# A change to a kernel

A Trainium2 kernel in Tile for eight cores. Each change is traced through the code before it is run; then its result is given, and at the end why.

## The inputs

From the reference program:

~~~python
D_MODEL = 2048
BATCH = 1
SEQ = 256
DEPTH = 2
ROPE_THETA = 10000.0
NORM_EPS = 1e-6
RET_HEADS = 8
RET_DK = D_MODEL // 32
RET_DV = D_MODEL // 16
RET_CHUNK = 128
CONV_WIDTH = D_MODEL // 2
CONV_K = 3
DIFF_HEADS = 8
DIFF_HEAD_DIM = D_MODEL // (2 * DIFF_HEADS)
ATTN_BLOCK = 128
FFN_HIDDEN = -(-8 * D_MODEL // (3 * 256)) * 256
RET_QK = RET_HEADS * RET_DK
RET_V = RET_HEADS * RET_DV
HYB_IN = 2 * RET_QK + 2 * RET_V + 3 * CONV_WIDTH
HYB_CAT = RET_V + CONV_WIDTH
DIFF_QKV = 2 * DIFF_HEADS * 2 * DIFF_HEAD_DIM + DIFF_HEADS * 2 * DIFF_HEAD_DIM
DIFF_CAT = DIFF_HEADS * 2 * DIFF_HEAD_DIM
N_EVEN = (DEPTH + 1) // 2
N_ODD = DEPTH // 2
kernel_name = "hybrid_retention_shortconv_diffattn_swiglu"
_drawn_inputs = setup_float32
def setup_float32(seed: int = 0) -> dict:
    key = jax.random.key(0)
    ks = jax.random.split(key, 18)
    nrm = jax.random.normal
    f32 = jnp.float32
    def gain(k, shape):
        return 1.0 + 0.02 * nrm(k, shape, f32)
    return {
        "x": nrm(ks[0], (BATCH, SEQ, D_MODEL), f32),
        "norm_mix": gain(ks[1], (DEPTH, D_MODEL)),
        "norm_ffn": gain(ks[2], (DEPTH, D_MODEL)),
        "hyb_w_in": nrm(ks[3], (N_EVEN, D_MODEL, HYB_IN), f32) * D_MODEL ** -0.5,
        "hyb_conv_w": nrm(ks[4], (N_EVEN, CONV_K, CONV_WIDTH), f32) * CONV_K ** -0.5,
        "hyb_w_out": nrm(ks[5], (N_EVEN, HYB_CAT, D_MODEL), f32) * HYB_CAT ** -0.5,
        "diff_w_qkv": nrm(ks[6], (N_ODD, D_MODEL, DIFF_QKV), f32) * D_MODEL ** -0.5,
        "diff_q_norm": gain(ks[7], (N_ODD, DIFF_HEAD_DIM)),
        "diff_k_norm": gain(ks[8], (N_ODD, DIFF_HEAD_DIM)),
        "diff_lambda_q1": 0.1 * nrm(ks[9], (N_ODD, DIFF_HEAD_DIM), f32),
        "diff_lambda_k1": 0.1 * nrm(ks[10], (N_ODD, DIFF_HEAD_DIM), f32),
        "diff_lambda_q2": 0.1 * nrm(ks[11], (N_ODD, DIFF_HEAD_DIM), f32),
        "diff_lambda_k2": 0.1 * nrm(ks[12], (N_ODD, DIFF_HEAD_DIM), f32),
        "diff_subln": gain(ks[13], (N_ODD, 2 * DIFF_HEAD_DIM)),
        "diff_w_out": nrm(ks[14], (N_ODD, DIFF_CAT, D_MODEL), f32) * DIFF_CAT ** -0.5,
        "ffn_w_gate": nrm(ks[15], (DEPTH, D_MODEL, FFN_HIDDEN), f32) * D_MODEL ** -0.5,
        "ffn_w_up": nrm(ks[16], (DEPTH, D_MODEL, FFN_HIDDEN), f32) * D_MODEL ** -0.5,
        "ffn_w_down": nrm(ks[17], (DEPTH, FFN_HIDDEN, D_MODEL), f32) * FFN_HIDDEN ** -0.5,
    }
def setup_float32(seed=0):
    import zlib
    import numpy as np
    out = dict(_drawn_inputs(seed))
    spreads = {}
    factors = {'norm_ffn': 3.062,
     'diff_q_norm': 5.393,
     'diff_k_norm': 5.447,
     'diff_lambda_q1': 3.565,
     'diff_subln': 26.984,
     'diff_lambda_q2': 2.738}
    for name, (base, spread) in spreads.items():
        noise = np.random.default_rng([zlib.crc32(name.encode()), seed]).standard_normal(out[name].shape)
        drawn = base * np.exp(spread * noise) if base else spread * noise
        out[name] = __import__('jax').numpy.asarray(drawn.astype(out[name].dtype))
    for name, factor in factors.items():
        out[name] = (out[name] * factor).astype(out[name].dtype)
    return out
def setup_inputs():
    return {k: jnp.asarray(v).astype(jnp.bfloat16) for k, v in setup_float32(0).items()}
~~~

## The kernel

This version passes the check below.

~~~python
import math
import numpy as np
import concourse.bass as bass
from concourse import mybir
BF = mybir.dt.bfloat16
F32 = mybir.dt.float32
H = mybir.dt.float16
AF = mybir.ActivationFunctionType
OP = mybir.AluOpType
ALL = [list(range(8))]
EPS = 1e-6
D = 2048
HID = 704
LAMBDA_INIT = 0.8 - 0.6 * math.exp(-0.3)
def input_shard_spec():
    c8 = ("core_a", "core_b", "hbm")
    return {
        "norm_ffn": (None, c8),
        "hyb_conv_w": (None, None, c8),
        "hyb_w_out": (None, None, c8),
        "diff_w_out": (None, None, c8),
        "ffn_w_gate": (None, None, c8),
        "ffn_w_up": (None, None, c8),
        "ffn_w_down": (None, None, c8),
    }
def _rope(dim):
    inv = 10000.0 ** (-np.arange(0, dim, 2, dtype=np.float32) / dim)
    ang = np.arange(256, dtype=np.float32)[:, None] * inv[None, :]
    return np.cos(ang).T, np.sin(ang).T
def _constants():
    c = {}
    c0, s0 = _rope(64)
    one = np.concatenate([c0, c0], 0)
    ones = np.concatenate([s0, s0], 0)
    k = 64 ** -0.5
    c1, s1 = _rope(128)
    c["tab"] = np.concatenate(
        [
            np.concatenate([one, one * k], 0),
            np.concatenate([ones, ones * k], 0),
        ],
        1,
    )
    c["tab1"] = np.concatenate([np.concatenate([c1, c1], 0), np.concatenate([s1, -s1], 0)], 1)
    rot0 = np.zeros((128, 128), np.float32)
    for b in (0, 64):
        for i in range(32):
            rot0[b + 32 + i, b + i] = -1.0
            rot0[b + i, b + 32 + i] = 1.0
    ident = np.eye(128, dtype=np.float32)
    q = np.arange(128)
    cmask = np.where(q[None, :] <= q[:, None], 0.0, -1e30).astype(np.float32)
    c["mats"] = np.concatenate([ident, rot0, cmask, np.full((128, 128), 1 / 128.0, np.float32),
                                np.full((128, 128), 1 / 256.0, np.float32)], 1)
    dec = np.zeros((8, 128, 256), np.float64)
    for h in range(8):
        lg = math.log(1.0 - 2.0 ** (-5.0 - h))
        dist = (q[None, :] - q[:, None]).astype(np.float64)
        dec[h, :, 0:128] = np.exp(lg * (dist + 128))
        dec[h, :, 128:256] = np.where(dist >= 0, np.exp(lg * np.maximum(dist, 0)), 0.0)
    c["dec"] = dec.astype(np.float32)
    return c
def kernel(tc, ins, outs):
    import ml_dtypes
    nc = tc.nc
    bf = ml_dtypes.bfloat16
    C = _constants()
    tab_d = nc.inline_tensor(C["tab"].astype(np.float32), name="c_tab")
    tab1_d = nc.inline_tensor(C["tab1"].astype(np.float32), name="c_tab1")
    mats_d = nc.inline_tensor(C["mats"].astype(bf), name="c_mats")
    dec_d = nc.inline_tensor(C["dec"].astype(np.float32), name="c_dec")
    idf_d = nc.inline_tensor(np.eye(128, dtype=np.float32), name="c_idf")
    out = outs[0]
    V, S, PE, G = nc.vector, nc.scalar, nc.tensor, nc.gpsimd
    pid = nc.sync.partition_id()
    gpid = nc.gpsimd.partition_id()
    SYNC = mybir.DependencyInfo(mybir.DependencyClass.Sync, mybir.DependencyReason.DATA)
    with (
        tc.sbuf_pool(name="cst", bufs=1) as cst,
        tc.sbuf_pool(name="wgt", bufs=1) as wgt,
        tc.sbuf_pool(name="xch", bufs=1) as xch,
        tc.sbuf_pool(name="wk", bufs=2) as wk,
        tc.psum_pool(name="pa", bufs=6) as pa,
        tc.psum_pool(name="ps", bufs=2) as psm,
    ):
        def acc(name="acc"):
            return pa.tile([128, 512], F32, tag="acc", name=name)
        def sm(name="sm"):
            return psm.tile([128, 512], F32, tag="sm", name=name)
        S.preload_act_table_set("natural_log_exp_and_others")
        epsc = cst.tile([128, 1], F32, name="epsc")
        V.memset(epsc[:], EPS)
        def rsq(o, i, scale=1.0):
            n = i.shape[0]
            S.activation(o, i, AF.Ln, bias=epsc[0:n, :], scale=scale)
            S.activation(o, o, AF.Exp, scale=-0.5)
        def silu(o, t, e):
            S.activation(e, t, AF.Exp, scale=-1.0)
            V.tensor_scalar(e, e, 1.0, None, OP.add)
            V.reciprocal(e, e)
            V.tensor_tensor(o, t, e, OP.mult)
        cat = [xch.tile([128, 8, 2, 128], H, name=f"cat{h}") for h in range(2)]
        xg = [xch.tile([128, 8, 2, 128], H, name=f"xg{h}") for h in range(2)]
        act = [xch.tile([128, 8, 6, 128], H, name=f"act{h}") for h in range(2)]
        act_s = [xch.tile([128, 6, 128], H, name=f"acts{h}") for h in range(2)]
        cat_s = [xch.tile([128, 2, 128], H, name=f"cats{h}") for h in range(2)]
        xg_s = [xch.tile([128, 2, 128], H, name=f"xgs{h}") for h in range(2)]
        st_r = [xch.tile([8, 128], F32, name=f"str{h}") for h in range(2)]
        st_s = [xch.tile([1, 128], F32, name=f"sts{h}") for h in range(2)]
        fin = [cat[h][:].rearrange("p r m t -> p r (m t)").bitcast(BF) for h in range(2)]
        fin_s = [xch.tile([128, 256], BF, name=f"fins{h}") for h in range(2)]
        w_in = wgt.tile([128, 16, 768], BF, name="w_in")
        w_qkv = w_in
        w_o = [wgt.tile([128, 16, 256], BF, name=f"w_o{l}") for l in range(2)]
        w_gu = wgt.tile([128, 16, 2 * HID], BF, name="w_gu")
        w_d = wgt.tile([128, 8, 6, 256], BF, name="w_d")
        hist = []
        def wdma(o, i):
            ins_ = nc.sync.dma_start(out=o, in_=i)
            hist.append(ins_)
            if len(hist) > 3:
                tc.add_manual_dep(ins_.ins, hist[-4].ins.name, SYNC, reason="dma window")
            return ins_
        def load_gu(l):
            up = ins["ffn_w_up"][l].rearrange("(k p) f -> p k f", p=128)
            wdma(w_gu[:, :, 704:768], up[:, :, 640:704])
            for k in range(0, 16, 2):
                wdma(w_gu[:, k:k + 2, 0:704],
                     ins["ffn_w_gate"][l, k * 128:(k + 2) * 128, :].rearrange("(k p) f -> p k f", p=128))
                wdma(w_gu[:, k:k + 2, 768:1408], up[:, k:k + 2, 0:640])
        def load_d(l):
            for r in range(8):
                b = r * HID
                wdma(w_d[:, r, 0:5, :], ins["ffn_w_down"][l, b:b + 640, :].rearrange("(j p) c -> p j c", p=128))
            wdma(w_d[0:64, :, 5, :],
                 ins["ffn_w_down"][l].rearrange("(r h) c -> h r c", r=8)[640:704, :, :])
        def load_o(l):
            for k in range(0, 16, 8):
                wdma(w_o[l][:, k:k + 8, :],
                     ins["hyb_w_out" if l == 0 else "diff_w_out"][0, k * 128:(k + 8) * 128, :].rearrange("(k p) f -> p k f", p=128))
        flat = [act[h][:].rearrange("p r j t -> p (r j t)") for h in range(2)]
        xn = [flat[h][:, 0:D].bitcast(BF) for h in range(2)]
        xs = [flat[h][:, D:2 * D] for h in range(2)]
        wdma(xn[0], ins["x"][0, 0:128, :])
        vecs = cst.tile([33, 128], BF, name="vecs")
        mats = cst.tile([128, 5, 128], BF, name="mats")
        tab = cst.tile([128, 2, 256], F32, name="tab")
        tab1 = cst.tile([128, 2, 256], F32, name="tab1")
        dec = cst.tile([128, 256], F32, name="dec")
        idf = cst.tile([128, 128], F32, name="idf")
        G.dma_start(out=mats[:], in_=mats_d[:, :].rearrange("p (a f) -> p a f", a=5))
        G.dma_start(out=vecs[0:16, :], in_=ins["norm_mix"][0].rearrange("(k p) -> k p", p=128))
        for i, (a, b) in enumerate(((0, 16), (1, 20))):
            G.dma_start(out=vecs[b:b + 2, :], in_=ins["norm_ffn"][a].rearrange("(k p) -> k p", p=128))
        G.dma_start(out=vecs[18:20, :], in_=ins["norm_mix"][1, bass.ds(gpid * 256, 256)].rearrange("(k p) -> k p", p=128))
        G.dma_start(out=vecs[22:25, :], in_=ins["hyb_conv_w"][0])
        G.dma_start(out=vecs[25:26, :], in_=ins["diff_q_norm"][:, :])
        G.dma_start(out=vecs[26:27, :], in_=ins["diff_k_norm"][:, :])
        G.dma_start(out=vecs[27:29, :], in_=ins["diff_subln"][0].rearrange("(k p) -> k p", p=128))
        for i, nm in enumerate(("diff_lambda_q1", "diff_lambda_k1", "diff_lambda_q2", "diff_lambda_k2")):
            G.dma_start(out=vecs[29 + i:30 + i, :], in_=ins[nm][:, :])
        G.dma_start(out=tab[:], in_=tab_d[:, :].rearrange("p (a f) -> p a f", a=2))
        G.dma_start(out=tab1[:], in_=tab1_d[:, :].rearrange("p (a f) -> p a f", a=2))
        G.dma_start(out=dec[:], in_=dec_d[bass.ds(gpid, 1), :, :].rearrange("a p f -> p (a f)"))
        G.dma_start(out=idf[:], in_=idf_d[:, :])
        xown = wk.tile([128, 2, 256], BF, name="xown", bufs=1)
        G.dma_start(out=xown[:], in_=ins["x"][0, :, bass.ds(gpid * 256, 256)].rearrange("(h p) c -> p h c", p=128))
        wi = ins["hyb_w_in"][0]
        wq = ins["diff_w_qkv"][0]
        def win(base, n, dst):
            kk = 16 if n == 64 else 8
            for k in range(0, 16, kk):
                wdma(w_in[:, k:k + kk, dst:dst + n],
                     wi[k * 128:(k + kk) * 128, bass.ds(pid * n + base, n)].rearrange("(k p) f -> p k f", p=128))
        win(0, 64, 0)
        win(512, 64, 64)
        win(1024, 128, 128)
        wdma(xn[1], ins["x"][0, 128:256, :])
        win(4096, 128, 256)
        win(5120, 128, 384)
        win(2048, 128, 512)
        win(3072, 128, 640)
        load_o(0)
        load_gu(0)
        load_d(0)
        idh = cst.tile([128, 128], H, name="idh")
        V.tensor_copy(idh[:], mats[:, 0, :])
        ident, ROT0, cmask, on128, on256 = (mats[:, i, :] for i in range(5))
        C0, S0 = (tab[:, i, :] for i in range(2))
        C1, S1 = (tab1[:, i, :] for i in range(2))
        on8 = cst.tile([8, 128], F32, name="on8")
        V.memset(on8[:], 1.0 / D)
        oncol = cst.tile([128, 1], BF, name="oncol")
        V.memset(oncol[:], 1.0)
        onf = cst.tile([128, 128], F32, name="onf")
        V.memset(onf[:], 1.0)
        uT = cst.tile([128, 258], F32, name="uT")
        V.memset(uT[:, 0:2], 0.0)
        for h in range(2):
            V.memset(act_s[h][64:128, 5, :], 0.0)
        vp = psm.tile([128, 1024], BF, tag="sm", name="vp")
        PE.transpose(vp[:, 0:33], vecs[0:33, :], ident[0:33, 0:33])
        vec = cst.tile([128, 33], F32, name="vec")
        V.tensor_copy(vec[:], vp[:, 0:33])
        g_mix0 = vec[:, 0:16]
        lprod = cst.tile([128, 2], F32, name="lprod")
        V.tensor_tensor(lprod[:, 0:1], vec[:, 29:30], vec[:, 30:31], OP.mult)
        V.tensor_tensor(lprod[:, 1:2], vec[:, 31:32], vec[:, 32:33], OP.mult)
        lps = sm("lps")
        PE.matmul(lps[:, 0:2], lhsT=onf[:], rhs=lprod[:], start=True, stop=True)
        lexp = cst.tile([128, 2], F32, name="lexp")
        S.activation(lexp[:], lps[:, 0:2], AF.Exp)
        nlam = cst.tile([128, 1], F32, name="nlam")
        V.tensor_tensor(nlam[:], lexp[:, 1:2], lexp[:, 0:1], OP.subtract)
        V.tensor_scalar(nlam[:], nlam[:], -LAMBDA_INIT, None, OP.add)
        subg = cst.tile([128, 2], F32, name="subg")
        V.tensor_scalar(subg[:], vec[:, 27:29], 1.0 - LAMBDA_INIT, None, OP.mult)
        xres = [cst.tile([128, 2, 128], F32, name=f"xres{h}") for h in range(2)]
        for h in range(2):
            xp = psm.tile([128, 1024], BF, tag="sm", name="xp")
            for m in range(2):
                PE.transpose(xp[:, m * 128:(m + 1) * 128], xown[:, h, m * 128:(m + 1) * 128], ident)
            V.tensor_copy(xres[h][:], xp[:, 0:256].rearrange("p (m t) -> p m t", m=2))
        with tc.collective(
            replica_groups=ALL, sems=30,
            shared_outs=[t[:] for t in (*cat, *xg, *act, *st_r)],
        ) as cc:
            sems = list(cc.sems)
            def bcast(dst, src, pat):
                sem = sems.pop()
                inc = cc.remote_dma_broadcast_einops(dst, src, remote_sem=sem, repeat=pat)
                cc.wait_inc(sem, inc, acquire=[dst])
            def prep(h):
                sq = flat[h][:, 2 * D:3 * D].bitcast(BF)
                ss = wk.tile([128, 1], F32, tag="t8", bufs=12, name="ssx")
                S.activation(sq, xn[h], AF.Square, accum_out=ss[:])
                rs = wk.tile([128, 1], F32, tag="t8", bufs=12, name="rsx")
                rsq(rs[:], ss[:], 1.0 / D)
                V.tensor_scalar(xs[h], xn[h], rs[:], None, OP.mult)
                for c in range(2):
                    tp = psm.tile([128, 8, 128], H, tag="sm", name="tp")
                    for j in range(8):
                        k = c * 8 + j
                        PE.transpose(tp[:, j, :], xs[h][:, k * 128:(k + 1) * 128], idh[:])
                    V.tensor_tensor(
                        xg[h][:, c * 4:(c + 1) * 4, :, :].rearrange("p r m t -> p (r m) t"), tp[:],
                        g_mix0[:, c * 8:(c + 1) * 8].unsqueeze(2).to_broadcast([128, 8, 128]), OP.mult)
            def kt(buf, k):
                return buf[:, k // 2, k % 2, :]
            kr0 = cst.tile([64, 256], H, name="kr0")
            v0 = [cst.tile([128, 128], H, name=f"v0_{h}") for h in range(2)]
            def stage_a0(h):
                t0 = h * 128
                p_qk = acc("p_qk")
                for k in range(16):
                    PE.matmul(p_qk[:, 0:128], lhsT=w_in[:, k, 0:128], rhs=kt(xg[h], k), start=k == 0, stop=k == 15)
                p_v = acc("p_v")
                for k in range(16):
                    PE.matmul(p_v[:, 0:128], lhsT=kt(xg[h], k), rhs=w_in[:, k, 128:256], start=k == 0, stop=k == 15)
                qk = wk.tile([128, 128], H, tag="t256", bufs=8, name="qk")
                S.copy(qk[:], p_qk[:, 0:128])
                S.copy(v0[h][:], p_v[:, 0:128])
                p_r = sm("p_r")
                PE.matmul(p_r[:, 0:128], lhsT=ROT0, rhs=qk[:], start=True, stop=True)
                t1 = wk.tile([128, 128], F32, tag="t512", bufs=10, name="t1")
                V.tensor_tensor(t1[:], qk[:], C0[:, t0:t0 + 128], OP.mult)
                t2 = wk.tile([128, 128], F32, tag="t512", bufs=10, name="t2")
                V.tensor_tensor(t2[:], p_r[:, 0:128], S0[:, t0:t0 + 128], OP.mult)
                qr = wk.tile([64, 128], H, tag="t256", bufs=8, name="qr")
                V.tensor_tensor(qr[:], t1[0:64, :], t2[0:64, :], OP.add)
                V.tensor_tensor(kr0[:, t0:t0 + 128], t1[64:128, :], t2[64:128, :], OP.add)
                nb = h + 1
                p_s = sm("p_s")
                for j in range(nb):
                    PE.matmul(p_s[:, j * 128:(j + 1) * 128], lhsT=kr0[:, j * 128:(j + 1) * 128], rhs=qr[:], start=True, stop=True)
                inn = wk.tile([128, 256], H, tag="t512", bufs=10, name="inn")
                V.tensor_tensor(inn[:, 0:nb * 128], p_s[:, 0:nb * 128], dec[:, 256 - nb * 128:256], OP.mult)
                p_cx = acc("p_cx")
                for i in range(2):
                    for k in range(16):
                        PE.matmul(p_cx[:, i * 128:(i + 1) * 128], lhsT=w_in[:, k, 256 + i * 128:384 + i * 128], rhs=kt(xg[h], k),
                                  start=k == 0, stop=k == 15)
                p_o = sm("p_o")
                for j in range(nb):
                    PE.matmul(p_o[:, 0:128], lhsT=v0[j][:], rhs=inn[:, j * 128:(j + 1) * 128], start=j == 0, stop=j == nb - 1)
                sq = wk.tile([128, 128], BF, tag="t256", bufs=8, name="sqo")
                S.activation(sq[:], p_o[:, 0:128], AF.Square)
                o_sb = wk.tile([128, 128], F32, tag="t512", bufs=10, name="o_sb")
                V.tensor_copy(o_sb[:], p_o[:, 0:128])
                p_ss = sm("p_ss")
                PE.matmul(p_ss[:, 0:128], lhsT=on128, rhs=sq[:], start=True, stop=True)
                rr = wk.tile([128, 128], F32, tag="t512", bufs=10, name="rr0")
                rsq(rr[:], p_ss[:, 0:128])
                V.tensor_tensor(o_sb[:], o_sb[:], rr[:], OP.mult)
                ccs = wk.tile([128, 128], F32, tag="t512", bufs=10, name="ccs")
                S.copy(ccs[:], p_cx[:, 0:128])
                V.tensor_tensor(uT[:, 2 + t0:130 + t0], ccs[:], p_cx[:, 128:256], OP.mult)
                y = wk.tile([128, 128], F32, tag="t512", bufs=10, name="y")
                V.tensor_scalar(y[:], uT[:, t0:t0 + 128], vec[:, 22:23], None, OP.mult)
                V.scalar_tensor_tensor(y[:], uT[:, 1 + t0:129 + t0], vec[:, 23:24], y[:], OP.mult, OP.add)
                V.scalar_tensor_tensor(y[:], uT[:, 2 + t0:130 + t0], vec[:, 24:25], y[:], OP.mult, OP.add)
                p_g = acc("p_g")
                for i in range(2):
                    for k in range(16):
                        PE.matmul(p_g[:, i * 128:(i + 1) * 128], lhsT=w_in[:, k, 512 + i * 128:640 + i * 128], rhs=kt(xg[h], k),
                                  start=k == 0, stop=k == 15)
                sg = wk.tile([128, 128], F32, tag="t512", bufs=10, name="sg")
                eg = wk.tile([128, 128], F32, tag="t512", bufs=10, name="eg")
                silu(sg[:], p_g[:, 0:128], eg[:])
                V.tensor_tensor(cat_s[h][:, 1, :], y[:], p_g[:, 128:256], OP.mult)
                V.tensor_tensor(cat_s[h][:, 0, :], o_sb[:], sg[:], OP.mult)
                bcast(cat[h][:], cat_s[h][:], "R p k f -> S p R k f")
            def norm_send(h, psum, gc):
                V.tensor_tensor(xres[h][:], xres[h][:], psum, OP.add)
                sq = wk.tile([128, 2, 128], BF, tag="t512", bufs=10, name="sqn")
                S.activation(sq[:], xres[h][:], AF.Square)
                for m in range(2):
                    V.tensor_scalar(xg_s[h][:, m, :], xres[h][:, m, :], vec[:, gc + m:gc + m + 1], None, OP.mult)
                bcast(xg[h][:], xg_s[h][:], "R p k f -> S p R k f")
                p_st = sm("p_st")
                for m in range(2):
                    PE.matmul(p_st[0:1, 0:128], lhsT=oncol[:], rhs=sq[:, m, :], start=m == 0, stop=m == 1)
                S.copy(st_s[h][:], p_st[0:1, 0:128])
                bcast(st_r[h][:], st_s[h][:], "R p f -> S (R p) f")
            def rstd(h):
                p_b = sm("p_b")
                PE.matmul(p_b[:, 0:128], lhsT=on8[:], rhs=st_r[h][:], start=True, stop=True)
                r = wk.tile([128, 128], F32, tag="t512", bufs=10, name="rstd")
                rsq(r[:], p_b[:, 0:128])
                return r
            def stage_b(l, h):
                p = acc("p_b")
                for m in range(2):
                    n = 0
                    for r in range(8):
                        for kk in range(2):
                            wkt = (r + 8 * kk) if l == 0 else (2 * r + kk)
                            PE.matmul(p[:, m * 128:(m + 1) * 128], lhsT=w_o[l][:, wkt, m * 128:(m + 1) * 128],
                                      rhs=cat[h][:, r, kk, :], start=n == 0, stop=n == 15)
                            n += 1
                norm_send(h, p[:, 0:256].rearrange("p (m t) -> p m t", m=2), 16 if l == 0 else 20)
            def stage_c(l, h):
                pg, pu, px = acc("pg"), acc("pu"), acc("px")
                slots = [(pg, i, i * 128) for i in range(4)] + [(pu, i, 768 + i * 128) for i in range(4)]
                slots += [(px, 0, 512), (px, 1, 640), (px, 2, 1280)]
                for k in range(16):
                    for p, i, w in slots:
                        PE.matmul(p[:, i * 128:(i + 1) * 128], lhsT=w_gu[:, k, w:w + 128], rhs=kt(xg[h], k),
                                  start=k == 0 and i == 0, stop=k == 15, skip_group_check=True)
                r = rstd(h)
                rb = r[:].unsqueeze(1).to_broadcast([128, 4, 128])
                v4 = lambda p: p[:].rearrange("p (a f) -> p a f", a=4)
                tg = wk.tile([128, 4, 128], F32, tag="t2k", bufs=7, name="tg")
                V.tensor_tensor(tg[:], v4(pg), rb, OP.mult)
                sg = wk.tile([128, 4, 128], F32, tag="t2k", bufs=7, name="sgc")
                eg = wk.tile([128, 4, 128], F32, tag="t2k", bufs=7, name="egc")
                silu(sg[:], tg[:], eg[:])
                tu = wk.tile([128, 4, 128], F32, tag="t2k", bufs=7, name="tu")
                V.tensor_tensor(tu[:], v4(pu), rb, OP.mult)
                V.tensor_tensor(act_s[h][:, 0:4, :], sg[:], tu[:], OP.mult)
                bcast(act[h][:, :, 0:4, :], act_s[h][:, 0:4, :], "R p k f -> S p R k f")
                tx = wk.tile([128, 3, 128], F32, tag="t2k", bufs=7, name="tx")
                V.tensor_tensor(tx[:], px[:, 0:384].rearrange("p (a f) -> p a f", a=3), rb[:, 0:3, :], OP.mult)
                sx = wk.tile([128, 2, 128], F32, tag="t1k", bufs=6, name="sx")
                ex = wk.tile([128, 2, 128], F32, tag="t1k", bufs=6, name="ex")
                silu(sx[:], tx[:, 0:2, :], ex[:])
                V.tensor_tensor(act_s[h][:, 4, :], sx[:, 0, :], tx[:, 2, :], OP.mult)
                V.tensor_tensor(act_s[h][0:64, 5, :], sx[0:64, 1, :], tx[64:128, 1, :], OP.mult)
                bcast(act[h][:, :, 4:6, :], act_s[h][:, 4:6, :], "R p k f -> S p R k f")
            dk = [(r, j) for r in range(8) for j in range(4)] + [(r, j) for r in range(8) for j in (4, 5)]
            def stage_d0(h):
                p = acc("p_d")
                for n, (r, j) in enumerate(dk):
                    kp = 64 if j == 5 else 128
                    for m in range(2):
                        PE.matmul(p[:, m * 128:(m + 1) * 128], lhsT=w_d[0:kp, r, j, m * 128:(m + 1) * 128],
                                  rhs=act[h][0:kp, r, j, :], start=n == 0 and m == 0, stop=n == 47, skip_group_check=True)
                norm_send(h, p[:, 0:256].rearrange("p (m t) -> p m t", m=2), 18)
            def stage_d1(h):
                p = acc("p_d1")
                for m in range(2):
                    PE.matmul(p[:, m * 128:(m + 1) * 128], lhsT=xres[h][:, m, :], rhs=idf[:], start=m == 0, stop=False, skip_group_check=True)
                for n, (r, j) in enumerate(dk):
                    kp = 64 if j == 5 else 128
                    PE.matmul(p[:, 0:256], lhsT=act[h][0:kp, r, j, :], rhs=w_d[0:kp, r, j, :],
                              start=False, stop=n == 47, skip_group_check=True)
                V.tensor_copy(fin_s[h][:], p[:, 0:256])
                bcast(fin[h], fin_s[h][:], "R p f -> S p R f")
                nc.sync.dma_start(out=out[0, h * 128:(h + 1) * 128, :].rearrange("p (r c) -> p r c", r=8), in_=fin[h])
            kr1 = cst.tile([128, 2, 256], F32, name="kr1")
            v1 = [cst.tile([128, 256], H, name=f"v1_{h}") for h in range(2)]
            scale = 128 ** -0.5
            def stage_a1(h):
                t0 = h * 128
                p_qk, p_v = acc("p_qk1"), acc("p_v1")
                for k in range(16):
                    for i in range(4):
                        PE.matmul(p_qk[:, i * 128:(i + 1) * 128], lhsT=w_qkv[:, k, i * 128:(i + 1) * 128], rhs=kt(xg[h], k),
                                  start=k == 0 and i == 0, stop=k == 15, skip_group_check=True)
                r = rstd(h)
                q4 = p_qk[:].rearrange("p (a f) -> p a f", a=4)
                rb = r[:].unsqueeze(1).to_broadcast([128, 4, 128])
                t = wk.tile([128, 4, 128], F32, tag="t2k", bufs=7, name="tqk")
                V.tensor_tensor(t[:], q4, rb, OP.mult)
                sq = wk.tile([128, 4, 128], BF, tag="t1k", bufs=6, name="sqk")
                S.activation(sq[:], t[:], AF.Square)
                qg = wk.tile([128, 4, 128], F32, tag="t2k", bufs=7, name="qg")
                V.tensor_scalar(qg[:, 0:2, :], t[:, 0:2, :], vec[:, 25:26], None, OP.mult)
                V.tensor_scalar(qg[:, 2:4, :], t[:, 2:4, :], vec[:, 26:27], None, OP.mult)
                for k in range(16):
                    PE.matmul(p_v[:, 0:256], lhsT=kt(xg[h], k), rhs=w_qkv[:, k, 512:768], start=k == 0, stop=k == 15)
                p_rc = sm("p_rc")
                PE.matmul(p_rc[:, 0:1], lhsT=st_r[h][:], rhs=on8[:, 0:1], start=True, stop=True)
                rc = wk.tile([128, 1], F32, tag="t8", bufs=12, name="rc")
                rsq(rc[:], p_rc[:, 0:1])
                S.activation(v1[h][:], p_v[:, 0:256], AF.Copy, scale=rc[:])
                p_ss = sm("p_ss1")
                PE.matmul(p_ss[:], lhsT=on128, rhs=sq[:].rearrange("p a f -> p (a f)"), start=True, stop=True)
                rr = wk.tile([128, 4, 128], F32, tag="t2k", bufs=7, name="rr1")
                rsq(rr[:], p_ss[:].rearrange("p (a f) -> p a f", a=4))
                cb = C1[:, t0:t0 + 128].unsqueeze(1).to_broadcast([128, 4, 128])
                sb = S1[:, t0:t0 + 128].unsqueeze(1).to_broadcast([128, 4, 128])
                u1 = wk.tile([128, 4, 128], F32, tag="t2k", bufs=7, name="u1")
                V.tensor_tensor(u1[:], qg[:], cb, OP.mult)
                u2 = wk.tile([128, 4, 128], F32, tag="t2k", bufs=7, name="u2")
                V.tensor_tensor(u2[0:64], qg[64:128], sb[64:128], OP.mult)
                V.tensor_tensor(u2[64:128], qg[0:64], sb[0:64], OP.mult)
                V.tensor_tensor(u1[:], u1[:], u2[:], OP.add)
                qr = wk.tile([128, 2, 128], F32, tag="t1k", bufs=6, name="qr1")
                V.tensor_tensor(qr[:], u1[:, 0:2, :], rr[:, 0:2, :], OP.mult)
                V.tensor_tensor(kr1[:, :, t0:t0 + 128], u1[:, 2:4, :], rr[:, 2:4, :], OP.mult)
                nk = (h + 1) * 128
                p_s = acc("p_s1")
                for m in range(2):
                    PE.matmul(p_s[:, m * 256:m * 256 + nk], lhsT=qr[:, m, :], rhs=kr1[:, m, 0:nk], start=m == 0, stop=False, skip_group_check=True)
                for m in range(2):
                    PE.matmul(p_s[:, m * 256 + t0:m * 256 + t0 + 128], lhsT=ident, rhs=cmask, start=False, stop=m == 1, skip_group_check=True)
                ps3 = p_s[:].rearrange("p (m k) -> p m k", m=2)
                mx = wk.tile([128, 2], F32, tag="t8", bufs=12, name="mx")
                V.tensor_reduce(mx[:], ps3[:, :, 0:nk], mybir.AxisListType.X, OP.max)
                nm = wk.tile([128, 2], F32, tag="t8", bufs=12, name="nm")
                V.tensor_scalar(nm[:], mx[:], -scale, None, OP.mult)
                pr = wk.tile([128, 2, 256], F32, tag="t2k", bufs=7, name="pr")
                sums = wk.tile([128, 2], F32, tag="t8", bufs=12, name="sums")
                for m in range(2):
                    S.activation(pr[:, m, 0:nk], ps3[:, m, 0:nk], AF.Exp, bias=nm[:, m:m + 1], scale=scale, accum_out=sums[:, m:m + 1])
                ri = wk.tile([128, 2], F32, tag="t8", bufs=12, name="ri")
                V.reciprocal(ri[:], sums[:])
                V.tensor_tensor(ri[:, 1:2], ri[:, 1:2], nlam[:], OP.mult)
                V.tensor_scalar(pr[:, 1, 0:nk], pr[:, 1, 0:nk], ri[:, 1:2], None, OP.mult)
                w = wk.tile([128, 256], H, tag="t512", bufs=10, name="wat")
                V.scalar_tensor_tensor(w[:, 0:nk], pr[:, 0, 0:nk], ri[:, 0:1], pr[:, 1, 0:nk], OP.mult, OP.add)
                p_t = psm.tile([128, 8, 128], H, tag="sm", name="p_t")
                for j in range(h + 1):
                    PE.transpose(p_t[:, j, :], w[:, j * 128:(j + 1) * 128], idh[:])
                wT = wk.tile([128, 2, 128], H, tag="t512", bufs=10, name="wT")
                S.copy(wT[:, 0:h + 1, :], p_t[:, 0:h + 1, :])
                p_o = sm("p_o1")
                for e in range(2):
                    for j in range(h + 1):
                        PE.matmul(p_o[:, e * 128:(e + 1) * 128], lhsT=v1[j][:, e * 128:(e + 1) * 128], rhs=wT[:, j, :],
                                  start=j == 0, stop=j == h)
                o3 = p_o[:, 0:256].rearrange("p (e f) -> p e f", e=2)
                sqo = wk.tile([128, 2, 128], BF, tag="t512", bufs=10, name="sqo1")
                S.activation(sqo[:], o3, AF.Square)
                p_so = sm("p_so")
                for e in range(2):
                    PE.matmul(p_so[:, 0:128], lhsT=on256, rhs=sqo[:, e, :], start=e == 0, stop=e == 1)
                ro = wk.tile([128, 128], F32, tag="t512", bufs=10, name="ro")
                rsq(ro[:], p_so[:, 0:128])
                for e in range(2):
                    V.scalar_tensor_tensor(cat_s[h][:, e, :], o3[:, e, :], subg[:, e:e + 1], ro[:], OP.mult, OP.mult)
                bcast(cat[h][:], cat_s[h][:], "R p k f -> S p R k f")
            for h in range(2):
                prep(h)
                stage_a0(h)
            for i in range(3):
                for k in range(0, 16, 8):
                    wdma(w_qkv[:, k:k + 8, i * 256:(i + 1) * 256],
                         wq[k * 128:(k + 8) * 128, bass.ds(pid * 256 + 2048 * i, 256)].rearrange("(k p) f -> p k f", p=128))
            load_o(1)
            for h in range(2):
                stage_b(0, h)
            for h in range(2):
                stage_c(0, h)
            load_gu(1)
            for h in range(2):
                stage_d0(h)
            load_d(1)
            for h in range(2):
                stage_a1(h)
            for h in range(2):
                stage_b(1, h)
            for h in range(2):
                stage_c(1, h)
            for h in range(2):
                stage_d1(h)
~~~

## The check

Each version is built for the chip and then run in the instruction-level simulator with its race detector on. The run must end, and the outputs must be finite and agree with the reference within bounds. A version can fail by a data race, a semaphore race, a deadlock, NaN or inf, wrong values, a read of memory that it has not written, or a refusal by the build. The simulator fills memory that was never written with NaN and refuses most reads of bytes that still belong to an earlier tile. Tile gives a tile its slot at its first write; tiles of one tag take their slots in the order in which the code first writes them, while other ready work may be reordered; a deadlock over slots is found when the kernel is built.

## Change 1, to the kernel above

~~~diff
--- before.py
+++ after.py
@@ -21,7 +21,7 @@
         "diff_w_out": (None, None, c8),
         "ffn_w_gate": (None, None, c8),
         "ffn_w_up": (None, None, c8),
-        "ffn_w_down": (None, None, c8),
+        "ffn_w_down": (None, c8, None),
     }
 def _rope(dim):
     inv = 10000.0 ** (-np.arange(0, dim, 2, dtype=np.float32) / dim)
@@ -95,17 +95,20 @@
             S.activation(o, i, AF.Ln, bias=epsc[0:n, :], scale=scale)
             S.activation(o, o, AF.Exp, scale=-0.5)
         def silu(o, t, e):
-            S.activation(e, t, AF.Exp, scale=-1.0)
-            V.tensor_scalar(e, e, 1.0, None, OP.add)
-            V.reciprocal(e, e)
-            V.tensor_tensor(o, t, e, OP.mult)
+            n = t.shape[0]
+            V.tensor_scalar(o, t, -40.0, None, OP.max)
+            S.activation(e, o, AF.Exp, scale=-1.0)
+            S.activation(e, e, AF.Ln, bias=onf[0:n, 0:1])
+            S.activation(e, e, AF.Exp, scale=-1.0)
+            V.tensor_tensor(o, o, e, OP.mult)
         cat = [xch.tile([128, 8, 2, 128], H, name=f"cat{h}") for h in range(2)]
         xg = [xch.tile([128, 8, 2, 128], H, name=f"xg{h}") for h in range(2)]
-        act = [xch.tile([128, 8, 6, 128], H, name=f"act{h}") for h in range(2)]
+        rs_r = [[xch.tile([128, 8, 128], H, name=f"rsr{h}{m}") for m in range(2)] for h in range(2)]
+        rs_s = [[xch.tile([128, 8, 128], H, name=f"rss{h}{m}") for m in range(2)] for h in range(2)]
         act_s = [xch.tile([128, 6, 128], H, name=f"acts{h}") for h in range(2)]
         cat_s = [xch.tile([128, 2, 128], H, name=f"cats{h}") for h in range(2)]
         xg_s = [xch.tile([128, 2, 128], H, name=f"xgs{h}") for h in range(2)]
-        st_r = [xch.tile([8, 128], F32, name=f"str{h}") for h in range(2)]
+        st_r = [xch.tile([128, 128], F32, name=f"str{h}") for h in range(2)]
         st_s = [xch.tile([1, 128], F32, name=f"sts{h}") for h in range(2)]
         fin = [cat[h][:].rearrange("p r m t -> p r (m t)").bitcast(BF) for h in range(2)]
         fin_s = [xch.tile([128, 256], BF, name=f"fins{h}") for h in range(2)]
@@ -113,7 +116,7 @@
         w_qkv = w_in
         w_o = [wgt.tile([128, 16, 256], BF, name=f"w_o{l}") for l in range(2)]
         w_gu = wgt.tile([128, 16, 2 * HID], BF, name="w_gu")
-        w_d = wgt.tile([128, 8, 6, 256], BF, name="w_d")
+        w_d = wgt.tile([128, 6, D], BF, name="w_d")
         hist = []
         def wdma(o, i):
             ins_ = nc.sync.dma_start(out=o, in_=i)
@@ -129,18 +132,17 @@
                      ins["ffn_w_gate"][l, k * 128:(k + 2) * 128, :].rearrange("(k p) f -> p k f", p=128))
                 wdma(w_gu[:, k:k + 2, 768:1408], up[:, k:k + 2, 0:640])
         def load_d(l):
-            for r in range(8):
-                b = r * HID
-                wdma(w_d[:, r, 0:5, :], ins["ffn_w_down"][l, b:b + 640, :].rearrange("(j p) c -> p j c", p=128))
-            wdma(w_d[0:64, :, 5, :],
-                 ins["ffn_w_down"][l].rearrange("(r h) c -> h r c", r=8)[640:704, :, :])
+            for j in range(5):
+                wdma(w_d[:, j, :], ins["ffn_w_down"][l, j * 128:(j + 1) * 128, :])
+            wdma(w_d[0:64, 5, :], ins["ffn_w_down"][l, 640:704, :])
         def load_o(l):
             for k in range(0, 16, 8):
                 wdma(w_o[l][:, k:k + 8, :],
                      ins["hyb_w_out" if l == 0 else "diff_w_out"][0, k * 128:(k + 8) * 128, :].rearrange("(k p) f -> p k f", p=128))
-        flat = [act[h][:].rearrange("p r j t -> p (r j t)") for h in range(2)]
-        xn = [flat[h][:, 0:D].bitcast(BF) for h in range(2)]
-        xs = [flat[h][:, D:2 * D] for h in range(2)]
+        xst = [xch.tile([128, D], BF, name=f"xst{h}") for h in range(2)]
+        xn = [xst[h][:] for h in range(2)]
+        scr = w_gu[:].rearrange("p k f -> p (k f)")
+        xs = [scr[:, 14336 + h * D:14336 + (h + 1) * D].bitcast(H) for h in range(2)]
         wdma(xn[0], ins["x"][0, 0:128, :])
         vecs = cst.tile([33, 128], BF, name="vecs")
         mats = cst.tile([128, 5, 128], BF, name="mats")
@@ -148,8 +150,8 @@
         tab1 = cst.tile([128, 2, 256], F32, name="tab1")
         dec = cst.tile([128, 256], F32, name="dec")
         idf = cst.tile([128, 128], F32, name="idf")
-        G.dma_start(out=mats[:], in_=mats_d[:, :].rearrange("p (a f) -> p a f", a=5))
-        G.dma_start(out=vecs[0:16, :], in_=ins["norm_mix"][0].rearrange("(k p) -> k p", p=128))
+        S.dma_start(out=mats[:], in_=mats_d[:, :].rearrange("p (a f) -> p a f", a=5))
+        S.dma_start(out=vecs[0:16, :], in_=ins["norm_mix"][0].rearrange("(k p) -> k p", p=128))
         for i, (a, b) in enumerate(((0, 16), (1, 20))):
             G.dma_start(out=vecs[b:b + 2, :], in_=ins["norm_ffn"][a].rearrange("(k p) -> k p", p=128))
         G.dma_start(out=vecs[18:20, :], in_=ins["norm_mix"][1, bass.ds(gpid * 256, 256)].rearrange("(k p) -> k p", p=128))
@@ -159,12 +161,9 @@
         G.dma_start(out=vecs[27:29, :], in_=ins["diff_subln"][0].rearrange("(k p) -> k p", p=128))
         for i, nm in enumerate(("diff_lambda_q1", "diff_lambda_k1", "diff_lambda_q2", "diff_lambda_k2")):
             G.dma_start(out=vecs[29 + i:30 + i, :], in_=ins[nm][:, :])
-        G.dma_start(out=tab[:], in_=tab_d[:, :].rearrange("p (a f) -> p a f", a=2))
-        G.dma_start(out=tab1[:], in_=tab1_d[:, :].rearrange("p (a f) -> p a f", a=2))
+        S.dma_start(out=tab[:], in_=tab_d[:, :].rearrange("p (a f) -> p a f", a=2))
         G.dma_start(out=dec[:], in_=dec_d[bass.ds(gpid, 1), :, :].rearrange("a p f -> p (a f)"))
-        G.dma_start(out=idf[:], in_=idf_d[:, :])
         xown = wk.tile([128, 2, 256], BF, name="xown", bufs=1)
-        G.dma_start(out=xown[:], in_=ins["x"][0, :, bass.ds(gpid * 256, 256)].rearrange("(h p) c -> p h c", p=128))
         wi = ins["hyb_w_in"][0]
         wq = ins["diff_w_qkv"][0]
         def win(base, n, dst):
@@ -174,35 +173,40 @@
                      wi[k * 128:(k + kk) * 128, bass.ds(pid * n + base, n)].rearrange("(k p) f -> p k f", p=128))
         win(0, 64, 0)
         win(512, 64, 64)
+        wdma(xn[1], ins["x"][0, 128:256, :])
         win(1024, 128, 128)
-        wdma(xn[1], ins["x"][0, 128:256, :])
         win(4096, 128, 256)
         win(5120, 128, 384)
         win(2048, 128, 512)
         win(3072, 128, 640)
-        load_o(0)
-        load_gu(0)
-        load_d(0)
+        wdma(xown[:], ins["x"][0, :, bass.ds(pid * 256, 256)].rearrange("(h p) c -> p h c", p=128))
         idh = cst.tile([128, 128], H, name="idh")
         V.tensor_copy(idh[:], mats[:, 0, :])
         ident, ROT0, cmask, on128, on256 = (mats[:, i, :] for i in range(5))
         C0, S0 = (tab[:, i, :] for i in range(2))
         C1, S1 = (tab1[:, i, :] for i in range(2))
-        on8 = cst.tile([8, 128], F32, name="on8")
+        on8 = cst.tile([128, 128], F32, name="on8")
         V.memset(on8[:], 1.0 / D)
-        oncol = cst.tile([128, 1], BF, name="oncol")
-        V.memset(oncol[:], 1.0)
+        onb = cst.tile([128, 128], BF, name="onb")
+        V.memset(onb[:], 1.0)
+        V.memset(w_d[64:128, 5, :], 0.0)
+        for h in range(2):
+            V.memset(st_r[h][:], 0.0)
         onf = cst.tile([128, 128], F32, name="onf")
         V.memset(onf[:], 1.0)
         uT = cst.tile([128, 258], F32, name="uT")
         V.memset(uT[:, 0:2], 0.0)
         for h in range(2):
             V.memset(act_s[h][64:128, 5, :], 0.0)
+        vec = cst.tile([128, 33], F32, name="vec")
+        gmx = cst.tile([128, 16], F32, name="gmx")
+        vp0 = psm.tile([128, 1024], BF, tag="sm", name="vp0")
+        PE.transpose(vp0[:, 0:16], vecs[0:16, :], ident[0:16, 0:16])
+        V.tensor_copy(gmx[:], vp0[:, 0:16])
+        g_mix0 = gmx[:]
         vp = psm.tile([128, 1024], BF, tag="sm", name="vp")
         PE.transpose(vp[:, 0:33], vecs[0:33, :], ident[0:33, 0:33])
-        vec = cst.tile([128, 33], F32, name="vec")
         V.tensor_copy(vec[:], vp[:, 0:33])
-        g_mix0 = vec[:, 0:16]
         lprod = cst.tile([128, 2], F32, name="lprod")
         V.tensor_tensor(lprod[:, 0:1], vec[:, 29:30], vec[:, 30:31], OP.mult)
         V.tensor_tensor(lprod[:, 1:2], vec[:, 31:32], vec[:, 32:33], OP.mult)
@@ -223,15 +227,15 @@
             V.tensor_copy(xres[h][:], xp[:, 0:256].rearrange("p (m t) -> p m t", m=2))
         with tc.collective(
             replica_groups=ALL, sems=30,
-            shared_outs=[t[:] for t in (*cat, *xg, *act, *st_r)],
+            shared_outs=[t[:] for t in (*cat, *xg, *rs_r[0], *rs_r[1], *st_r)],
         ) as cc:
             sems = list(cc.sems)
             def bcast(dst, src, pat):
                 sem = sems.pop()
-                inc = cc.remote_dma_broadcast_einops(dst, src, remote_sem=sem, repeat=pat)
+                inc = cc.remote_dma_broadcast_einops(dst, src, remote_sem=sem, **{"rearrange" if pat.startswith("R P S") else "repeat": pat})
                 cc.wait_inc(sem, inc, acquire=[dst])
             def prep(h):
-                sq = flat[h][:, 2 * D:3 * D].bitcast(BF)
+                sq = scr[:, 14336 + (2 + h) * D:14336 + (3 + h) * D]
                 ss = wk.tile([128, 1], F32, tag="t8", bufs=12, name="ssx")
                 S.activation(sq, xn[h], AF.Square, accum_out=ss[:])
                 rs = wk.tile([128, 1], F32, tag="t8", bufs=12, name="rsx")
@@ -319,9 +323,9 @@
                 bcast(xg[h][:], xg_s[h][:], "R p k f -> S p R k f")
                 p_st = sm("p_st")
                 for m in range(2):
-                    PE.matmul(p_st[0:1, 0:128], lhsT=oncol[:], rhs=sq[:, m, :], start=m == 0, stop=m == 1)
+                    PE.matmul(p_st[:, 0:128], lhsT=onb[:], rhs=sq[:, m, :], start=m == 0, stop=m == 1)
                 S.copy(st_s[h][:], p_st[0:1, 0:128])
-                bcast(st_r[h][:], st_s[h][:], "R p f -> S (R p) f")
+                bcast(st_r[h][0:8, :], st_s[h][:], "R p f -> S (R p) f")
             def rstd(h):
                 p_b = sm("p_b")
                 PE.matmul(p_b[:, 0:128], lhsT=on8[:], rhs=st_r[h][:], start=True, stop=True)
@@ -358,7 +362,6 @@
                 tu = wk.tile([128, 4, 128], F32, tag="t2k", bufs=7, name="tu")
                 V.tensor_tensor(tu[:], v4(pu), rb, OP.mult)
                 V.tensor_tensor(act_s[h][:, 0:4, :], sg[:], tu[:], OP.mult)
-                bcast(act[h][:, :, 0:4, :], act_s[h][:, 0:4, :], "R p k f -> S p R k f")
                 tx = wk.tile([128, 3, 128], F32, tag="t2k", bufs=7, name="tx")
                 V.tensor_tensor(tx[:], px[:, 0:384].rearrange("p (a f) -> p a f", a=3), rb[:, 0:3, :], OP.mult)
                 sx = wk.tile([128, 2, 128], F32, tag="t1k", bufs=6, name="sx")
@@ -366,24 +369,35 @@
                 silu(sx[:], tx[:, 0:2, :], ex[:])
                 V.tensor_tensor(act_s[h][:, 4, :], sx[:, 0, :], tx[:, 2, :], OP.mult)
                 V.tensor_tensor(act_s[h][0:64, 5, :], sx[0:64, 1, :], tx[64:128, 1, :], OP.mult)
-                bcast(act[h][:, :, 4:6, :], act_s[h][:, 4:6, :], "R p k f -> S p R k f")
-            dk = [(r, j) for r in range(8) for j in range(4)] + [(r, j) for r in range(8) for j in (4, 5)]
+            def stage_d(h):
+                for m in range(2):
+                    for c in range(2):
+                        p = acc("p_d")
+                        for i in range(4):
+                            r = c * 4 + i
+                            for j in range(6):
+                                PE.matmul(p[:, i * 128:(i + 1) * 128], lhsT=w_d[:, j, (2 * r + m) * 128:(2 * r + m + 1) * 128],
+                                          rhs=act_s[h][:, j, :], start=j == 0, stop=j == 5)
+                        o = rs_s[h][m][:, c * 4:(c + 1) * 4, :].rearrange("p r f -> p (r f)")
+                        if c == 0:
+                            S.copy(o, p[:])
+                        else:
+                            V.tensor_copy(o, p[:])
+                    bcast(rs_r[h][m][:], rs_s[h][m][:], "R P S F -> S P R F")
             def stage_d0(h):
-                p = acc("p_d")
-                for n, (r, j) in enumerate(dk):
-                    kp = 64 if j == 5 else 128
-                    for m in range(2):
-                        PE.matmul(p[:, m * 128:(m + 1) * 128], lhsT=w_d[0:kp, r, j, m * 128:(m + 1) * 128],
-                                  rhs=act[h][0:kp, r, j, :], start=n == 0 and m == 0, stop=n == 47, skip_group_check=True)
+                stage_d(h)
+                p = acc("p_rs")
+                for m in range(2):
+                    for r in range(8):
+                        PE.matmul(p[:, m * 128:(m + 1) * 128], lhsT=idh[:], rhs=rs_r[h][m][:, r, :], start=r == 0, stop=r == 7)
                 norm_send(h, p[:, 0:256].rearrange("p (m t) -> p m t", m=2), 18)
             def stage_d1(h):
+                stage_d(h)
                 p = acc("p_d1")
                 for m in range(2):
-                    PE.matmul(p[:, m * 128:(m + 1) * 128], lhsT=xres[h][:, m, :], rhs=idf[:], start=m == 0, stop=False, skip_group_check=True)
-                for n, (r, j) in enumerate(dk):
-                    kp = 64 if j == 5 else 128
-                    PE.matmul(p[:, 0:256], lhsT=act[h][0:kp, r, j, :], rhs=w_d[0:kp, r, j, :],
-                              start=False, stop=n == 47, skip_group_check=True)
+                    PE.matmul(p[:, m * 128:(m + 1) * 128], lhsT=xres[h][:, m, :], rhs=idf[:], start=True, stop=False)
+                    for r in range(8):
+                        PE.matmul(p[:, m * 128:(m + 1) * 128], lhsT=rs_r[h][m][:, r, :], rhs=idh[:], start=False, stop=r == 7)
                 V.tensor_copy(fin_s[h][:], p[:, 0:256])
                 bcast(fin[h], fin_s[h][:], "R p f -> S p R f")
                 nc.sync.dma_start(out=out[0, h * 128:(h + 1) * 128, :].rearrange("p (r c) -> p r c", r=8), in_=fin[h])
@@ -473,6 +487,12 @@
                 bcast(cat[h][:], cat_s[h][:], "R p k f -> S p R k f")
             for h in range(2):
                 prep(h)
+            load_o(0)
+            load_gu(0)
+            load_d(0)
+            wdma(tab1[:], tab1_d[:, :].rearrange("p (a f) -> p a f", a=2))
+            wdma(idf[:], idf_d[:, :])
+            for h in range(2):
                 stage_a0(h)
             for i in range(3):
                 for k in range(0, 16, 8):
~~~

### Trace

1. Hunks in order.
 - Spec: `ffn_w_down` is split by rows, 704×2048 per core.
 - `silu`: max, Exp, Ln, Exp, mult; reads `onf`.
 - Tiles: `act` goes; `rs_r`, `rs_s` and `xst` come; `st_r` and `on8` grow to 128 partitions; `w_d` becomes `[128, 6, D]`.
 - `load_d` is rewritten; `xs` and the square scratch move into `w_gu`.
 - Small loads change queues; `tab1`, `idf`, `load_o(0)`, `load_gu(0)` and `load_d(0)` move after both `prep` calls.
 - New memsets, `onb`, `gmx`, PSUM tile `vp0` (tag `sm`).
 - `bcast` gains a `rearrange` form; `p_st` fills 128 partitions.
 - `stage_d` replaces the activation broadcast; `stage_d0` and `stage_d1` sum eight partials.

2. Does SBUF still hold everything? Bytes per partition: `wgt` 24,576 + 16,384 + 45,056 + 24,576 = 110,592. `xch`: 8,192 each for `cat`, `xg`, `rs_r`, `rs_s` and `xst`, plus 3,072 and five pairs of 1,024, gives 49,152. `cst` is near 16,100 and `wk` near 29,000. The sum is about 205,000. The Trainium skill's SBUF page gives about 208 KiB usable, 212,992, so roughly 8,000 remain.

3. Is the scratch inside `w_gu`? `scr` has 16×1408 = 22,528 elements. `xs[0]` is 14336–16383 and `xs[1]` 16384–18431. The squares take 18432–20479 and 20480–22527, ending exactly at the edge. `load_gu(0)` overwrites these bytes, and it is now written after `prep(0)` and `prep(1)`, whose transposes read `xs`. Both go through tile `w_gu`, so Tile orders the DMA behind them. Columns 0:704, 704:768 and 768:1408 then replace every byte before `stage_c`. `xn` has its own tile `xst`.

4. Can the moved loads form a cycle? Tag `sm` is written as `vp0`, `vp`, `lps`, two `xp`, then `tp`. `xp` needs `xown`, now a `wdma` after the `win` loads. Those wait on `hist[-4]`, all earlier loads. `load_gu(0)` waits on `prep`, but comes later in the code than `xown`. The chain runs forward only, so two slots cause delay and no cycle.

5. Are moved reads still written first? `tab1` is first read in `stage_a1` and `idf` in `stage_d1`, both after their `wdma`. `vecs[0:16]` comes by the ACT queue and rows 16–32 by GpSimd; `vp0` reads only rows 0–15 into `gmx`, while `vp` reads all 33. `onf` is memset before any `silu` call.

6. Is `silu` right? With o = max(t, −40), e is at most e^40, about 2.4e17, finite in fp32. `Ln` with bias 1 gives ln(1+exp(−o)); `Exp` with scale −1 gives the sigmoid; `o*e` is the product. Large positive t gives e = 0, ln 1 = 0, sigmoid 1. Only −40 and below is altered, where the true result is about 1e-16. In `stage_a0`, t is one PSUM input to Vector, which is legal, and o is SBUF. First writes become `tg, sgc, egc, tu`; five `t2k` tiles per `stage_c` fit seven slots.

7. Do the padded operands hold NaN? `w_d[64:128, 5, :]` is memset to zero, and `load_d` writes only rows 0–63 of j = 5, in both layers. `act_s[h][64:128, 5, :]` is also zeroed and never rewritten. `st_r` is zeroed in all 128 rows; broadcasts write 0–7. With `on8` at 1/D the product sums eight real rows and 120 zeros, in both `rstd` and `p_rc`.

8. Is the partial product right? `act_s` j = 0..3 holds hidden rows 0–511, j = 4 rows 512–639, j = 5 rows 640–703; `load_d` places rows j*128 + p alike. For m = 0, c = 0, r = 0 the weights are columns 0–127; for m = 1, c = 1, i = 3, r = 7 they are 1920–2047. Core r owns columns 256r to 256r+255, so block 2r+m matches its `xres[:, m]`. Four column blocks share a bank and each `start` clears bits across it. The PSUM page says only bits are cleared, not data, and the earlier blocks have already stopped, so their sums survive.

9. Exchange: source `[P, S, F]` and destination `[P, R, F]` under `"R P S F -> S P R F"` send slice S to core S at slot R. The helper's internals are not printed; shapes agree. `stage_d0` adds eight slots through `idh`. `stage_d1` puts `xres.T` down with `start=True`, then adds eight transposed slots, one m at a time; m = 1's start comes after m = 0's stop. The fp32-then-fp16 group accumulates into an fp32 tile. Fp16 rounding of partials is about 5e-4 relative, small beside bf16 output.

10. The removed `act` broadcast also ordered buffer reuse across cores; is each reuse still covered? `xg` and `st_r` are overwritten in `stage_d0` only after a peer holds every core's `rs_r[h][0]` and `[1]`. Each core sends those after all six `act_s` parts, hence after its `xg` matmuls and `rstd`. `rs_r` is rewritten in layer 1 only after every core's `stage_b(1)` send of `xg`, which follows its `stage_d0` sum. `fin` aliases `cat`: a peer sends it after all layer-1 `rs_r`, which follow each core's `stage_b(1)` reads. The second `cat` send follows all `stage_d0` sends of `xg`, after `stage_b(0)`.

11. Could a peer write `st_r` before the local memset? The memset precedes `tc.collective`, whose `shared_outs` lists `st_r`, and peers wait for ready signals. A peer's first statistics also need this core's `cat`, though the memset is not a link in that chain.

12. Semaphores: `stage_a0` 2, `stage_b(0)` 4, `stage_d0` 8, `stage_a1` 2, `stage_b(1)` 4, `stage_d1` 6. That is 26 of 30, each popped once. `rs_s` is rewritten in layer 1 by ScalarE and VectorE; the earlier send's read is a tile access, and receipt by all cores has already been implied.

13. PSUM tag `acc`: three tiles in `stage_c`, four `p_d` plus one sum per half, six slots. `p_rs` waits for remote data, but every core sends half 0 before its own wait, so no cross-core cycle appears.

14. No fault was established. The riskiest access is the remote write into `rs_r` and `xg` without the old broadcast; the `p_rs` sum followed by `norm_send` closes it. The unseen `rearrange` form is the remaining doubt. The forecast is that the version passes.

Verdict before the run: it passes the check (chance of passing: 82 in 100).

### Result

The version passed the check.

## Why change 1 passed

A near version produced NaN or inf:

~~~text
concourse.bass_interp.WorkerFailure: Worker process crashed during simulation: 1 (exit code 1), 2 (exit code 1), 4 (exit code 1), 5 (exit code 1), 6 (exit code 1), 8 (exit code 1)
Worker 1 raised bass_rust.NonfiniteError: dt.float32@tg_898_set:[[512, 128], [1, 512]]_acted has 21835 nonfinite elements, 33.31756591796875%
(The other workers' errors are in this exception's `raised`, and on stderr.)
~~~

From that version to this one:

~~~diff
--- before.py
+++ after.py
@@ -96,9 +96,10 @@
             S.activation(o, o, AF.Exp, scale=-0.5)
         def silu(o, t, e):
-            S.activation(e, t, AF.Exp, scale=-1.0)
-            V.tensor_scalar(e, e, 1e18, 1.0, OP.min, OP.add)
-            S.activation(e, e, AF.Ln)
+            n = t.shape[0]
+            V.tensor_scalar(o, t, -40.0, None, OP.max)
+            S.activation(e, o, AF.Exp, scale=-1.0)
+            S.activation(e, e, AF.Ln, bias=onf[0:n, 0:1])
             S.activation(e, e, AF.Exp, scale=-1.0)
-            V.scalar_tensor_tensor(o, t, -100.0, e, OP.max, OP.mult)
+            V.tensor_tensor(o, o, e, OP.mult)
         cat = [xch.tile([128, 8, 2, 128], H, name=f"cat{h}") for h in range(2)]
         xg = [xch.tile([128, 8, 2, 128], H, name=f"xg{h}") for h in range(2)]
@@ -180,9 +181,4 @@
         win(3072, 128, 640)
         wdma(xown[:], ins["x"][0, :, bass.ds(pid * 256, 256)].rearrange("(h p) c -> p h c", p=128))
-        load_o(0)
-        load_gu(0)
-        load_d(0)
-        wdma(tab1[:], tab1_d[:, :].rearrange("p (a f) -> p a f", a=2))
-        wdma(idf[:], idf_d[:, :])
         idh = cst.tile([128, 128], H, name="idh")
         V.tensor_copy(idh[:], mats[:, 0, :])
@@ -492,4 +488,10 @@
             for h in range(2):
                 prep(h)
+            load_o(0)
+            load_gu(0)
+            load_d(0)
+            wdma(tab1[:], tab1_d[:, :].rearrange("p (a f) -> p a f", a=2))
+            wdma(idf[:], idf_d[:, :])
+            for h in range(2):
                 stage_a0(h)
             for i in range(3):
~~~

Why it holds: `xs` and the square scratch of `prep` live in `w_gu`, flat elements 14336 to 22527 (rows k = 10 from column 256 through k = 15). The shared bytes stay right because `load_gu(0)` stands after both `prep` calls, so Tile lands the weights over the scratch.

In the near version `load_gu(0)` stood before `prep`. Code order fixes the tile dependency, so `xs` (fp16 bits) and the squares overwrote loaded gate and up weights. `stage_c` then read them as bf16. No access is unordered, so no race is reported.

The message names `tg`, an `_acted` value, with 21835 of 65536 elements nonfinite. The only activation that reads `tg` is `S.activation(e, t, AF.Exp, scale=-1.0)` in `silu`: Exp of -`tg` passes fp32 range below about -88, and `OP.min` came only afterwards. A third of gates below -88 does not fit intact weights, whose columns have norm about 1, applied to activations of order 3. The kernel before the change ran the same unclamped Exp on intact weights and passed.

In the passing version `V.tensor_scalar(o, t, -40.0, None, OP.max)` bounds Exp first. Clamp without the move, or move without the clamp, is not run; by the code the clamp alone would keep this Exp finite and leave the weights corrupt. The order rule comes from the code and Tile's dependency tracking.

The trace in hindsight. The forecast was right. Step 3 decided it: it asked who owns the scratch bytes in `w_gu` and closed it with `load_gu(0)` written after both `prep` calls. Step 6 closed the second half by bounding e at e^40 before the logarithm. The space sum, the element ranges, the 26 of 30 semaphores and the `t2k` count recompute as stated. Step 9 rested on the unprinted internals of the `rearrange` form, and step 11 on ready signals whose code is not printed; the result settles both for the simulator, not for a chip.

To carry over. When scratch is placed inside a weight tile, check that the weight load is written after the last scratch use: Tile orders both ways without a race, but the wrong order leaves scratch as weights. A clamp after Exp does not keep Exp itself finite.
